# Batched matrix product of a with b transposed, via bfloat16 tiles

A Trainium2 kernel in Tile, and a series of changes to it. Each change is traced through the code, then its result is given.

The sixteen batches are handled as eight pairs; tile `n` is the pair's `a` (even `n`) or `b` (odd `n`), loaded into slot `n % NL` of `ld`, and gpsimd turns each landed tile into one count of `s_go`. Vector casts the two halves of K into `ha`, `wa`, `hb` and `wb`, tensor transposes 128-wide blocks into the PSUM buffer `tp`, and scalar and vector copy these out to `ta` and `tb`. Tensor multiplies them into `ps`, scalar copies `ps` into slot `n % NO` of `ob`, and sync stores each batch once `s_out` allows it. Before scalar refills an `ob` slot it waits for `landed(n - NO)`, the completion count of the slot's earlier store. All of this stands in a critical section ordered by hand-written semaphores; only the closing transfer of the last rows stands outside, where `TileContext` makes the waits.

## The reference

~~~python
import numpy as np
def setup_inputs():
    batch, m, k, n = 16, 512, 512, 512
    return {
        "a": np.random.randn(batch, m, k).astype(np.float32),
        "b": np.random.randn(batch, n, k).astype(np.float32),
    }
def reference(a: np.ndarray, b: np.ndarray) -> np.ndarray:
    return np.matmul(a, b.transpose(0, 2, 1)).astype(np.float32)
import numpy as _np_drawn
_drawn = setup_inputs
def setup_inputs():
    _np_drawn.random.seed(41569602)
    return _drawn()
~~~

## The kernel

This version passes the check below.

~~~python
from contextlib import ExitStack
import concourse.bass as bass
import concourse.tile as tile
from concourse import bass_utils, mybir
from concourse._compat import with_exitstack
from concourse.masks import make_identity
@with_exitstack
def kernel_body(
    ctx: ExitStack,
    tc: tile.TileContext,
    a: bass.AP,
    b: bass.AP,
    out: bass.AP,
):
    nc = tc.nc
    P = 128
    batch, M, K = a.shape
    _, N, _ = b.shape
    J = M // P
    KO = K // P
    HP = P // 2
    HK = K // 2
    pairs = batch // 2
    f32 = mybir.dt.float32
    bf16 = mybir.dt.bfloat16
    NL = 7
    NO = 7
    def sbuf(name, shape, dtype):
        return ctx.enter_context(nc.sbuf_tensor(name, shape, dtype))
    def sem(name):
        return tc.alloc_semaphore(name)
    with tc.tile_critical(no_gpsimd_drain=True):
        ident = sbuf("ident", [P, P], bf16)
        one = sbuf("one", [P, 1], f32)
        ld = sbuf("ld", [P, NL, 2 * J, K], f32)
        ha, wa, hb, wb = (
            sbuf(name, [P, 2 * J, HK], bf16) for name in ("ha", "wa", "hb", "wb")
        )
        ta = sbuf("ta", [P, KO, 2 * J * P], bf16)
        tb = sbuf("tb", [P, KO, 2 * J * P], bf16)
        ob = sbuf("ob", [P, NO, J, N], f32)
        tp = ctx.enter_context(nc.psum_tensor("tp", [P, 4, 2 * J, P], bf16))
        ps = ctx.enter_context(nc.psum_tensor("ps", [P, 4, N], f32))
        s_set = sem("s_set")
        s_ld = [sem(f"s_ld{i}") for i in range(NL)]
        s_st = [sem(f"s_st{i}") for i in range(NO)]
        s_go = sem("s_go")
        s_wa = sem("s_wa")
        s_wb = sem("s_wb")
        s_ca = sem("s_ca")
        s_cb = sem("s_cb")
        s_da = sem("s_da")
        s_ta = sem("s_ta")
        s_tb = sem("s_tb")
        s_ea = sem("s_ea")
        s_eb = sem("s_eb")
        s_mm = sem("s_mm")
        s_pv = sem("s_pv")
        s_out = sem("s_out")
        nc.gpsimd.memset(ident[:], 0.0).then_inc(s_set, 1)
        nc.gpsimd.wait_ge(s_set, 1)
        nc.gpsimd.affine_select(
            out=ident[:], in_=ident[:], compare_op=mybir.AluOpType.not_equal, fill=1.0,
            base=0, pattern=[[-1, P]], channel_multiplier=1,
        ).then_inc(s_set, 1)
        def load(n, engine):
            u, slot = n // 2, n % NL
            src = (a if n % 2 == 0 else b)[2 * u:2 * u + 2].rearrange(
                "e (p j) k -> (e p) j k", j=2 * J
            )
            engine.dma_start(ld[:, slot], src).then_inc(s_ld[slot], 16)
        def landed(n):
            return s_st[n % NO], 16 * (n // NO + 1)
        def store(n, lo=0, hi=J):
            return nc.sync.dma_start(
                out[n].rearrange("(p j) n -> p j n", j=J)[:, lo:hi], ob[:, n % NO, lo:hi]
            )
        load(0, nc.scalar)
        load(1, nc.sync)
        for n in range(2, NL):
            load(n, nc.scalar)
        for n in range(2 * pairs):
            nc.gpsimd.wait_ge(s_ld[n % NL], 16 * (n // NL + 1)).then_inc(s_go, 1)
        nc.sync.wait_ge(s_ld[0], 32)
        for n in range(batch):
            nc.sync.wait_ge(s_out, n + 1)
            store(n, hi=J if n < batch - 1 else J - 1).then_inc(landed(n)[0], 16)
        def taker(engine):
            return lambda s, n: engine.wait_ge(s, n).then_inc(s, -n)
        dve = nc.vector.engine
        take = taker(nc.vector)
        nc.vector.nop().then_inc(s_eb, 2)
        nc.vector.nop().then_inc(s_da, 1)
        nc.vector.wait_ge(s_set, 2)
        with nc.Fori(0, pairs, engines=[dve]) as u:
            for x, (h, w, s_c, s_w) in enumerate(
                ((ha, wa, s_ca, s_wa), (hb, wb, s_cb, s_wb))
            ):
                src = ld[:, bass.ds((u * 2 + x) % NL, 1)].rearrange("p o j k -> p (o j) k")
                take(s_go, 1)
                if x == 0:
                    take(s_da, 1)
                nc.vector.tensor_copy(out=h[:, :J, :], in_=src[:, :J, :HK])
                nc.vector.tensor_copy(
                    out=h[:, J:, :], in_=src[:, J:, :HK]
                ).then_inc(s_c, 1)
                nc.vector.tensor_copy(out=w[:], in_=src[:, :, HK:]).then_inc(s_w, 1)
            for ko in range(KO):
                if ko == 0:
                    take(s_wa, 1)
                    take(s_da, 1)
                    nc.vector.tensor_copy(out=ha[:], in_=wa[:]).then_inc(s_ca, 1)
                take(s_tb, 1)
                if ko == 1:
                    take(s_wb, 1)
                    nc.vector.tensor_copy(out=hb[:], in_=wb[:]).then_inc(s_cb, 1)
                nc.vector.tensor_copy(
                    out=tb[:, ko, :],
                    in_=tp[:, 2 + ko % 2].rearrange("k j p -> k (j p)"),
                ).then_inc(s_eb, 1)
        act = nc.scalar.engine
        nc.scalar.nop().then_inc(s_ea, 2)
        nc.scalar.copy(out=one[:], in_=nc.const_aps.tensor(1.0, (P, 1), f32))
        for u in range(pairs):
            for ko in range(KO):
                nc.scalar.wait_ge(s_ta, KO * u + ko + 1)
                for e in range(2):
                    c = nc.scalar.copy(
                        out=ta[:, ko, e * J * P:(e + 1) * J * P].rearrange(
                            "k (j p h) -> k j p h", j=J, h=2
                        ),
                        in_=tp[:, ko % 2, :, e * HP:(e + 1) * HP].rearrange(
                            "k (h j) p -> k j p h", h=2
                        ),
                    )
                c.then_inc(s_ea, 1)
            for n in (2 * u + NL, 2 * u + NL + 1):
                if n < 2 * pairs:
                    load(n, nc.scalar)
            for e in range(2):
                n = 2 * u + e
                if n >= NO:
                    nc.scalar.wait_ge(*landed(n - NO))
                for j in range(J):
                    nc.scalar.wait_ge(s_mm, J * n + j + 1)
                    c = nc.scalar.copy(
                        out=ob[:, n % NO, j, :].rearrange("m (p j) -> m p j", j=2 * J),
                        in_=ps[:, j, :].rearrange("m (j p) -> m p j", j=2 * J),
                    )
                    if e == 0:
                        c.then_inc(s_pv, 1)
                    elif j in (0, J - 1):
                        c.then_inc(s_out, 1)
        pe = nc.tensor.engine
        take = taker(nc.tensor)
        with nc.Fori(0, pairs, engines=[pe]):
            with nc.Fori(0, 2, engines=[pe]):
                for x, (h, s_c, s_t, s_e) in enumerate(
                    ((ha, s_ca, s_ta, s_ea), (hb, s_cb, s_tb, s_eb))
                ):
                    take(s_c, 1)
                    for g in range(2):
                        take(s_e, 1)
                        for j in range(2 * J):
                            t = nc.tensor.transpose(
                                tp[:, 2 * x + g, j, :], h[:, j, g * P:(g + 1) * P], ident[:]
                            )
                            if x == 1 and g == 0 and j == 0:
                                t.then_inc(s_da, 1)
                        t.then_inc(s_t, 1)
            for e in range(2):
                for jj in range(0, J, 2):
                    if e == 1:
                        take(s_pv, 2)
                    for kk in range(0, KO, 2):
                        for j in (jj, jj + 1):
                            for ko in (kk, kk + 1):
                                if (e, jj, j) == (0, 0, 0) and ko >= 2:
                                    nc.tensor.wait_ge(s_ea, ko - 1)
                                    nc.tensor.wait_ge(s_eb, ko - 1)
                                t = nc.tensor.matmul(
                                    ps[:, j, :],
                                    ta[:, ko, (e * J + j) * P:(e * J + j + 1) * P],
                                    tb[:, ko, :].rearrange("k (j p) -> k j p", j=2 * J)[
                                        :, :, e * HP:(e + 1) * HP
                                    ],
                                    start=(ko == 0),
                                    stop=(ko == KO - 1),
                                )
                            if kk == KO - 2:
                                t.then_inc(s_mm, 1)
    with tc.tile_critical(sync_engine=act, no_gpsimd_drain=True):
        for n in range(batch - NO, batch):
            nc.scalar.wait_ge(*landed(n))
    waits = nc.cur_bb.bb.instructions[-1]
    last = store(batch - 1, lo=J - 1)
    tc.add_manual_dep(
        last.ins,
        waits.name,
        mybir.DependencyInfo(mybir.DependencyClass.NoSync, mybir.DependencyReason.DATA),
        reason="order of issue",
    )
_INS = ['a', 'b']
_OUTS = [((16, 512, 512), 'float32')]
def kernel(**inputs):
    import numpy as _np
    import concourse.bacc as _bacc
    import concourse.tile as _tile
    from concourse import mybir as _mybir
    from concourse.bass_utils import run_bass_kernel_spmd as _run
    nc = _bacc.Bacc("TRN2", target_bir_lowering=False, num_devices=1)
    arrays, args = {}, []
    for name in _INS:
        a = _np.ascontiguousarray(inputs[name])
        if a.dtype.kind in "iu":
            a = a.astype(_np.int64)
        arrays[f"in_{name}_dram"] = a
        args.append(nc.dram_tensor(f"in_{name}_dram", a.shape, _mybir.dt.from_np(a.dtype), kind="ExternalInput").ap())
    for i, (shape, dtype) in enumerate(_OUTS):
        dt = _mybir.dt.from_np(_np.dtype(dtype))
        args.append(nc.dram_tensor(f"out_{i}_dram", shape, dt, kind="ExternalOutput").ap())
    with _tile.TileContext(nc) as tc:
        kernel_body(tc, *args)
    r = _run(nc, [arrays], core_ids=[0])
    got = tuple(r.results[0][f"out_{i}_dram"] for i in range(len(_OUTS)))
    return got[0]
~~~

## The check

Each version is built for the chip and then run in the instruction-level simulator with its race detector on. The run must end, and the outputs must be finite and agree with the reference within bounds. A version can fail by a data race (a PSUM bank conflict among them), a semaphore race, a deadlock, NaN or inf, wrong values, a read of memory that it has not written, or a refusal by the build. The simulator fills memory that was never written with NaN and refuses most reads of bytes that still belong to an earlier tile. Tile gives a tile its slot at its first write; tiles of one tag take their slots in the order in which the code first writes them, while other ready work may be reordered; a deadlock over slots is found when the kernel is built.

## Change 1, to the kernel above

~~~diff
--- before.py
+++ after.py
@@ -25,6 +25,7 @@
     bf16 = mybir.dt.bfloat16
     NL = 7
     NO = 7
+    X = 11
     def sbuf(name, shape, dtype):
         return ctx.enter_context(nc.sbuf_tensor(name, shape, dtype))
     def sem(name):
@@ -39,6 +40,7 @@
         ta = sbuf("ta", [P, KO, 2 * J * P], bf16)
         tb = sbuf("tb", [P, KO, 2 * J * P], bf16)
         ob = sbuf("ob", [P, NO, J, N], f32)
+        turn = sbuf("turn", [P, 2, 16], f32)
         tp = ctx.enter_context(nc.psum_tensor("tp", [P, 4, 2 * J, P], bf16))
         ps = ctx.enter_context(nc.psum_tensor("ps", [P, 4, N], f32))
         s_set = sem("s_set")
@@ -57,6 +59,8 @@
         s_mm = sem("s_mm")
         s_pv = sem("s_pv")
         s_out = sem("s_out")
+        s_x = sem("s_x")
+        s_y = sem("s_y")
         nc.gpsimd.memset(ident[:], 0.0).then_inc(s_set, 1)
         nc.gpsimd.wait_ge(s_set, 1)
         nc.gpsimd.affine_select(
@@ -71,9 +75,10 @@
             engine.dma_start(ld[:, slot], src).then_inc(s_ld[slot], 16)
         def landed(n):
             return s_st[n % NO], 16 * (n // NO + 1)
-        def store(n, lo=0, hi=J):
-            return nc.sync.dma_start(
-                out[n].rearrange("(p j) n -> p j n", j=J)[:, lo:hi], ob[:, n % NO, lo:hi]
+        def store(n, lo=0, hi=J, step=1, part=slice(0, P), engine=nc.sync):
+            rows = slice(lo, hi, step)
+            return engine.dma_start(
+                out[n].rearrange("(p j) n -> p j n", j=J)[part, rows], ob[part, n % NO, rows]
             )
         load(0, nc.scalar)
         load(1, nc.sync)
@@ -81,10 +86,24 @@
             load(n, nc.scalar)
         for n in range(2 * pairs):
             nc.gpsimd.wait_ge(s_ld[n % NL], 16 * (n // NL + 1)).then_inc(s_go, 1)
+        nc.gpsimd.wait_ge(s_out, X + 1)
+        for i in range(4):
+            nc.gpsimd.dma_start(
+                turn[:5], a[0, :5, :64].rearrange("p (x k) -> p x k", x=2)[:, :, :16]
+            ).then_inc(s_y, 16)
+            for part in (slice(20 + i, 32, 4), slice(96 + i, P, 4)):
+                store(X, step=J - 1, part=part, engine=nc.gpsimd).then_inc(s_y, 16)
         nc.sync.wait_ge(s_ld[0], 32)
         for n in range(batch):
             nc.sync.wait_ge(s_out, n + 1)
-            store(n, hi=J if n < batch - 1 else J - 1).then_inc(landed(n)[0], 16)
+            if n != X:
+                store(n, hi=J if n < batch - 1 else J - 1).then_inc(landed(n)[0], 16)
+                continue
+            store(n, lo=1, hi=J - 1).then_inc(landed(n)[0], 16)
+            store(n, step=J - 1, part=slice(32, 96)).then_inc(s_x, 16)
+            for i in range(4):
+                store(n, step=J - 1, part=slice(i, 16, 4)).then_inc(s_x, 16)
+            store(n, step=J - 1, part=slice(16, 20)).then_inc(s_x, 16)
         def taker(engine):
             return lambda s, n: engine.wait_ge(s, n).then_inc(s, -n)
         dve = nc.vector.engine
@@ -190,6 +209,8 @@
                             if kk == KO - 2:
                                 t.then_inc(s_mm, 1)
     with tc.tile_critical(sync_engine=act, no_gpsimd_drain=True):
+        nc.scalar.wait_ge(s_x, 16 * 6)
+        nc.scalar.wait_ge(s_y, 16 * 12)
         for n in range(batch - NO, batch):
             nc.scalar.wait_ge(*landed(n))
     waits = nc.cur_bb.bb.instructions[-1]
~~~

The store of batch 11 is cut into pieces issued from the sync and gpsimd queues, interleaved with four small loads into `turn`, with `s_x` and `s_y` counting completions. Two things are to be checked: whether the pieces together write every row of `out[X]` once, and whether successive writes of `turn[:5]` are ordered against each other.

For batch 11 sync writes rows 1 and 2 of every partition with `lo=1, hi=J - 1`; the pieces with `step=J - 1` take rows 0 and 3. Sync's cover partitions 32 to 95, 0 to 15 and 16 to 19. Gpsimd's `slice(20 + i, 32, 4)` and `slice(96 + i, P, 4)` cover 20 to 31 and 96 to 127 over four passes. Each row of `out[X]` is written once.

All four small loads write `turn[:5]` and are issued from gpsimd with two stores between neighbours. Each adds 16 to `s_y`, but the only wait on `s_y` is scalar's, for 192, in the closing section. The Trainium skill, "DMA: Bandwidth & Descriptors", states that two DMAs on one engine and queue are not ordered in their writes; only a waited completion semaphore orders them.

So the load of pass 1 may write `turn[:5]` while that of pass 0 is still writing: a data race. All four bring the same elements of `a[0]` and nothing reads `turn`, so a chip's outputs would not be harmed.

Verdict: it fails with a data race.

Result: the version failed with a data race.

~~~text
RaceCondition: Single-core race (core 0)
WRITE(turn) without proper synchronization with prior op WRITE(turn) that updates s_y to 16, but this WRITE only waited on s_y >= 0. Both are SDMA packets (numbered per (queue, engine) ring, over the whole run, in the order their producers registered them): prior is packets on SWDGE queue 0 (qPoolDynamic) engines 0,1,2,3,4 (#0 on engine 0); current is packets on SWDGE queue 0 (qPoolDynamic) engines 0,1,2,3,4 (#3 on engine 0): same ring (engine 0), but no packet from #0 up to (not including) #3 carries DMB or WB, and a bit on the later packet itself orders nothing before it. Remedy: DMB or WB o [cut]
[cut]
~~~

## Change 2, to the kernel above

~~~diff
--- before.py
+++ after.py
@@ -25,6 +25,8 @@
     bf16 = mybir.dt.bfloat16
     NL = 7
     NO = 7
+    EARLY = 8
+    SW = 5
     def sbuf(name, shape, dtype):
         return ctx.enter_context(nc.sbuf_tensor(name, shape, dtype))
     def sem(name):
@@ -71,10 +73,11 @@
             engine.dma_start(ld[:, slot], src).then_inc(s_ld[slot], 16)
         def landed(n):
             return s_st[n % NO], 16 * (n // NO + 1)
-        def store(n, lo=0, hi=J):
-            return nc.sync.dma_start(
-                out[n].rearrange("(p j) n -> p j n", j=J)[:, lo:hi], ob[:, n % NO, lo:hi]
-            )
+        def store(n):
+            nc.sync.wait_ge(s_out, n + 1)
+            nc.sync.dma_start(
+                out[n].rearrange("(p j) n -> p j n", j=J), ob[:, n % NO]
+            ).then_inc(landed(n)[0], 16)
         load(0, nc.scalar)
         load(1, nc.sync)
         for n in range(2, NL):
@@ -82,9 +85,8 @@
         for n in range(2 * pairs):
             nc.gpsimd.wait_ge(s_ld[n % NL], 16 * (n // NL + 1)).then_inc(s_go, 1)
         nc.sync.wait_ge(s_ld[0], 32)
-        for n in range(batch):
-            nc.sync.wait_ge(s_out, n + 1)
-            store(n, hi=J if n < batch - 1 else J - 1).then_inc(landed(n)[0], 16)
+        for n in range(batch - 1):
+            store(n)
         def taker(engine):
             return lambda s, n: engine.wait_ge(s, n).then_inc(s, -n)
         dve = nc.vector.engine
@@ -190,10 +192,12 @@
                             if kk == KO - 2:
                                 t.then_inc(s_mm, 1)
     with tc.tile_critical(sync_engine=act, no_gpsimd_drain=True):
-        for n in range(batch - NO, batch):
+        for n in range(batch - NO, batch - 1):
             nc.scalar.wait_ge(*landed(n))
     waits = nc.cur_bb.bb.instructions[-1]
-    last = store(batch - 1, lo=J - 1)
+    last = nc.sync.dma_start(
+        out[batch - 1].rearrange("(p j) n -> p j n", j=J), ob[:, (batch - 1) % NO]
+    )
     tc.add_manual_dep(
         last.ins,
         waits.name,
~~~

The last batch is stored whole after the final critical section instead of in two parts, and `store` now does its own wait and increment. Two things are to be checked: whether the last store reads `ob[:, (batch - 1) % NO]` only after scalar has filled all `J` rows, and whether the closing `landed` waits cover every store that increments `s_st`.

Scalar fills `ob[:, 1]` for batch 15 inside the first critical section. Sync's stores there end with batch 14, so sync itself waits for no more than `s_out >= 15`. The last `nc.sync.dma_start` stands outside both critical sections, where `TileContext` tracks reads and writes and makes the waits. To it the first section is one unit that writes `ob`, and the last store reads `ob`. That read after write puts the store behind the end of the section, with all four row copies of batch 15 done. The `NoSync` edge adds only an order of issue.

`store` adds 16 to `s_st[n % NO]` for batches 0 to 14. Slot 0 takes batches 0, 7 and 14, and `landed(14)` asks for 48. Slots 2 to 6 take two stores each, and `landed(9)` to `landed(13)` ask for 32. Slot 1 takes batches 1 and 8, and scalar waited for `landed(8)`, 32, before it filled batch 15. Every counted store is covered, and nothing rewrites slot 1 while the last store reads it.

Verdict: it passes the check.

Result: the version passed the check.

## Change 3, to the kernel above

~~~diff
--- before.py
+++ after.py
@@ -29,20 +29,31 @@
         return ctx.enter_context(nc.sbuf_tensor(name, shape, dtype))
     def sem(name):
         return tc.alloc_semaphore(name)
+    ld = sbuf("ld", [P, NL, 2 * J, K], f32)
+    ob = sbuf("ob", [P, NO, J, N], f32)
+    s_ld = [sem(f"s_ld{i}") for i in range(NL)]
+    def load(n, engine):
+        u, slot = n // 2, n % NL
+        src = (a if n % 2 == 0 else b)[2 * u:2 * u + 2].rearrange(
+            "e (p j) k -> (e p) j k", j=2 * J
+        )
+        return engine.dma_start(ld[:, slot], src)
+    nc.scalar.dma_start(ob[:, 5:7].rearrange("p a j k -> p (a j) k"), a[0:2].rearrange("e (p j) k -> (e p) j k", j=2*J))
+    with tc.tile_critical(no_gpsimd_drain=True):
+        load(1, nc.sync).then_inc(s_ld[1], 16)
+        for n in range(2, NL):
+            load(n, nc.scalar).then_inc(s_ld[n], 16)
     with tc.tile_critical(no_gpsimd_drain=True):
         ident = sbuf("ident", [P, P], bf16)
         one = sbuf("one", [P, 1], f32)
-        ld = sbuf("ld", [P, NL, 2 * J, K], f32)
         ha, wa, hb, wb = (
             sbuf(name, [P, 2 * J, HK], bf16) for name in ("ha", "wa", "hb", "wb")
         )
         ta = sbuf("ta", [P, KO, 2 * J * P], bf16)
         tb = sbuf("tb", [P, KO, 2 * J * P], bf16)
-        ob = sbuf("ob", [P, NO, J, N], f32)
         tp = ctx.enter_context(nc.psum_tensor("tp", [P, 4, 2 * J, P], bf16))
         ps = ctx.enter_context(nc.psum_tensor("ps", [P, 4, N], f32))
         s_set = sem("s_set")
-        s_ld = [sem(f"s_ld{i}") for i in range(NL)]
         s_st = [sem(f"s_st{i}") for i in range(NO)]
         s_go = sem("s_go")
         s_wa = sem("s_wa")
@@ -63,25 +74,18 @@
             out=ident[:], in_=ident[:], compare_op=mybir.AluOpType.not_equal, fill=1.0,
             base=0, pattern=[[-1, P]], channel_multiplier=1,
         ).then_inc(s_set, 1)
-        def load(n, engine):
-            u, slot = n // 2, n % NL
-            src = (a if n % 2 == 0 else b)[2 * u:2 * u + 2].rearrange(
-                "e (p j) k -> (e p) j k", j=2 * J
-            )
-            engine.dma_start(ld[:, slot], src).then_inc(s_ld[slot], 16)
         def landed(n):
             return s_st[n % NO], 16 * (n // NO + 1)
         def store(n, lo=0, hi=J):
             return nc.sync.dma_start(
                 out[n].rearrange("(p j) n -> p j n", j=J)[:, lo:hi], ob[:, n % NO, lo:hi]
             )
-        load(0, nc.scalar)
-        load(1, nc.sync)
-        for n in range(2, NL):
-            load(n, nc.scalar)
         for n in range(2 * pairs):
-            nc.gpsimd.wait_ge(s_ld[n % NL], 16 * (n // NL + 1)).then_inc(s_go, 1)
-        nc.sync.wait_ge(s_ld[0], 32)
+            if n == 0:
+                nc.gpsimd.nop().then_inc(s_go, 1)
+            else:
+                nc.gpsimd.wait_ge(s_ld[n % NL], 16 * ((n - 1) // NL + 1)).then_inc(s_go, 1)
+        nc.sync.wait_ge(s_ld[0], 16)
         for n in range(batch):
             nc.sync.wait_ge(s_out, n + 1)
             store(n, hi=J if n < batch - 1 else J - 1).then_inc(landed(n)[0], 16)
@@ -136,7 +140,7 @@
                 c.then_inc(s_ea, 1)
             for n in (2 * u + NL, 2 * u + NL + 1):
                 if n < 2 * pairs:
-                    load(n, nc.scalar)
+                    load(n, nc.scalar).then_inc(s_ld[n % NL], 16)
             for e in range(2):
                 n = 2 * u + e
                 if n >= NO:
~~~

The early loads and the `ld` and `ob` allocations move ahead of the main critical section, and the transfer of `a[0:2]` targets `ob[:, 5:7]` without an explicit semaphore. Two things are to be checked: whether the `s_ld` thresholds match the increments each slot now receives, and whether `ld[:, 0]` holds `a[0:2]` when vector first copies from it.

Slot 0 of `s_ld` now receives 16 from tile 7 and 16 from tile 14, as the first transfer names no semaphore. The formula `16 * ((n - 1) // NL + 1)` gives 16 for n = 7 and 32 for n = 14, and sync's wait for 16 is tile 7. Slot 1 receives tiles 1, 8 and 15 against 16, 32 and 48; slots 2 to 6 receive two loads against 16 and 32. The thresholds match.

The transfer of `a[0:2]` writes `ob[:, 5:7]`. The early critical section loads tiles 1 to 6, into slots 1 to 6 of `ld`. The first writer of `ld[:, 0]` is tile 7, which scalar issues in pair 0 after its four `s_ta` waits, and these need tensor's transposes of vector's copies.

Gpsimd's `nop` gives the first `s_go`, and vector's `src` for `u = 0`, `x = 0` is slot `(0 * 2 + 0) % 7`, which is 0. Vector's first copy therefore reads `ld[:, 0]` before anything has written it.

Verdict: it reads memory that it has not written, or goes out of bounds.

Result: the version read memory that it had not written, or went out of bounds.

~~~text
RuntimeError: Attempt to read data for sbuf tensor ld (id: 6) accessed memory that's uninitialized
~~~

## Change 4, to the kernel above

~~~diff
--- before.py
+++ after.py
@@ -25,6 +25,7 @@
     bf16 = mybir.dt.bfloat16
     NL = 7
     NO = 7
+    X = 1
     def sbuf(name, shape, dtype):
         return ctx.enter_context(nc.sbuf_tensor(name, shape, dtype))
     def sem(name):
@@ -39,6 +40,7 @@
         ta = sbuf("ta", [P, KO, 2 * J * P], bf16)
         tb = sbuf("tb", [P, KO, 2 * J * P], bf16)
         ob = sbuf("ob", [P, NO, J, N], f32)
+        turn = sbuf("turn", [5, 2, 2, 16], f32)
         tp = ctx.enter_context(nc.psum_tensor("tp", [P, 4, 2 * J, P], bf16))
         ps = ctx.enter_context(nc.psum_tensor("ps", [P, 4, N], f32))
         s_set = sem("s_set")
@@ -57,6 +59,8 @@
         s_mm = sem("s_mm")
         s_pv = sem("s_pv")
         s_out = sem("s_out")
+        s_x = sem("s_x")
+        s_y = sem("s_y")
         nc.gpsimd.memset(ident[:], 0.0).then_inc(s_set, 1)
         nc.gpsimd.wait_ge(s_set, 1)
         nc.gpsimd.affine_select(
@@ -70,10 +74,15 @@
             )
             engine.dma_start(ld[:, slot], src).then_inc(s_ld[slot], 16)
         def landed(n):
-            return s_st[n % NO], 16 * (n // NO + 1)
+            return s_st[n % NO], 16 * (n // NO + (n % NO not in (X, X + 1)))
         def store(n, lo=0, hi=J):
             return nc.sync.dma_start(
                 out[n].rearrange("(p j) n -> p j n", j=J)[:, lo:hi], ob[:, n % NO, lo:hi]
+            )
+        def store_two(engine, lo, hi, rows=slice(0, J)):
+            return engine.dma_start(
+                out[X:X + 2].rearrange("e (p j) n -> p e j n", j=J)[lo:hi, :, rows],
+                ob[lo:hi, X % NO:X % NO + 2, rows],
             )
         load(0, nc.scalar)
         load(1, nc.sync)
@@ -81,10 +90,25 @@
             load(n, nc.scalar)
         for n in range(2 * pairs):
             nc.gpsimd.wait_ge(s_ld[n % NL], 16 * (n // NL + 1)).then_inc(s_go, 1)
+            if n == NL:
+                nc.gpsimd.wait_ge(s_out, X + 2)
+                for i, parts in enumerate(((32, 62), (62, 63, 64))):
+                    nc.gpsimd.dma_start(
+                        turn[:, i], a[0, :5, :64].rearrange("p (x k) -> p x k", x=2)[:, :, :16]
+                    ).then_inc(s_y, 16)
+                    for lo, hi in zip(parts, parts[1:]):
+                        for j in range(i + 1):
+                            store_two(
+                                nc.gpsimd, lo, hi, slice(j, J, i + 1)
+                            ).then_inc(s_y, 16)
         nc.sync.wait_ge(s_ld[0], 32)
         for n in range(batch):
             nc.sync.wait_ge(s_out, n + 1)
-            store(n, hi=J if n < batch - 1 else J - 1).then_inc(landed(n)[0], 16)
+            if n == X + 1:
+                for lo, hi in ((0, 32), (64, P)):
+                    store_two(nc.sync, lo, hi).then_inc(s_x, 16)
+            elif n != X:
+                store(n, hi=J if n < batch - 1 else J - 1).then_inc(landed(n)[0], 16)
         def taker(engine):
             return lambda s, n: engine.wait_ge(s, n).then_inc(s, -n)
         dve = nc.vector.engine
@@ -139,7 +163,10 @@
                     load(n, nc.scalar)
             for e in range(2):
                 n = 2 * u + e
-                if n >= NO:
+                if n == X + NO:
+                    nc.scalar.wait_ge(s_x, 16 * 2)
+                    nc.scalar.wait_ge(s_y, 16 * 7)
+                elif n >= NO and n != X + 1 + NO:
                     nc.scalar.wait_ge(*landed(n - NO))
                 for j in range(J):
                     nc.scalar.wait_ge(s_mm, J * n + j + 1)
~~~

Batches 1 and 2 are stored together in partition pieces from sync and gpsimd, counted by `s_x` and `s_y`, with two small loads into `turn`. Two things are to be checked: whether `landed` matches the increments `s_st[1]` and `s_st[2]` still receive, and whether scalar's waits on `s_x` and `s_y` cover every piece before `ob` slots 1 and 2 are rewritten.

Batches 1 and 2 no longer add to `s_st`, so `s_st[1]` receives 16 from store 8 and 16 from store 15, and `s_st[2]` receives 16 from store 9. For these slots `landed` drops the added one: `landed(8)` is 16, `landed(9)` is 16 and `landed(15)` is 32. Store 15 needs `s_out >= 16`, so only store 8 can meet scalar's wait for 16 before batch 15.

Sync's two pieces cover partitions 0 to 31 and 64 to 127 and give `s_x` 32. Gpsimd's cover 32 to 61 whole, then 62 and 63 in two row sets each; with two loads into separate halves of `turn` that is seven transfers, 112 on `s_y`. Scalar waits for 32 and 112 before batch 8 rewrites slot 1. Batch 9 rewrites slot 2 later in the same queue, and every piece carried both batches.

Gpsimd gives `s_go` for tile 7 before it waits for `s_out >= 3`. Pairs 0 to 3 have their tiles by then, so `s_out` reaches 3 in pair 1.

Verdict: it passes the check.

Result: the version passed the check.

## Change 5, on top of change 4

~~~diff
--- before.py
+++ after.py
@@ -74,7 +74,7 @@
             )
             engine.dma_start(ld[:, slot], src).then_inc(s_ld[slot], 16)
         def landed(n):
-            return s_st[n % NO], 16 * (n // NO + (n % NO not in (X, X + 1)))
+            return s_st[n % NO], 16 * (n // NO + 1)
         def store(n, lo=0, hi=J):
             return nc.sync.dma_start(
                 out[n].rearrange("(p j) n -> p j n", j=J)[:, lo:hi], ob[:, n % NO, lo:hi]
~~~

`landed` returns to one threshold formula for all slots, while batches 1 and 2 keep reporting through `s_x` and `s_y`. Two things are to be checked: whether `s_st[1]` can reach `landed(8)` before scalar fills `ob` for batch 15, and whether `s_st[2]` receives enough increments for the final wait on `landed(9)`.

In the version it starts from, batches 1 and 2 add to `s_x` and `s_y` only, so `s_st[1]` gets 16 from store 8 and 16 from `store(15, hi=J - 1)`. `landed(8)` is now `16 * (8 // 7 + 1)`, which is 32. Scalar waits for it after finishing batch 14 and before the first copy of batch 15, when `s_st[1]` stands at 16.

The missing 16 must come from store 15 on sync. Store 14 stands ahead of it and waits for `s_out >= 15`. The fifteenth count is given by scalar's copy of batch 15 with `j == 0`, right behind scalar's wait, and `s_out` stays at 14. So sync waits for scalar's copy, and scalar waits for a store behind sync's wait: the circle is closed.

`s_st[2]` receives only 16, from store 9, while `landed(9)` asks for 32. The closing section would hold there as well, but scalar stops at batch 15 and never gets that far.

Verdict: it deadlocks.

Result: the version deadlocked.

~~~text
DeadlockException: Deadlock detected!
simulate(): machine quiescent with 5 timeline(s) still parked — deadlock:
  Core 0: SP waits for ACT, ACT waits for SP.
  The program has branches, so an instruction said to be still to come may never run.
  Core 0: SP is stuck at I-123 (DMACopy, kernel.py:79): s_out (Sem127) is 14 and must be >= 15. ACT I-395 (TensorCopy, kernel.py:173) would add 1, but comes 1 instruction after I-394, where ACT is stuck; 1 more instruction would add to it.
  Core 0: ACT is stuck at I-394 (EventSemaphore, just before kernel.py:173): s_st1 (Sem109) is 16 and must be >= 32. SP I-125 (DMACopy, kernel.py:79) would add 16, but comes 1 instruction after I-123, where SP is stuck.
[cut]
~~~

## Change 6, on top of change 4

~~~diff
--- before.py
+++ after.py
@@ -104,11 +104,7 @@
         nc.sync.wait_ge(s_ld[0], 32)
         for n in range(batch):
             nc.sync.wait_ge(s_out, n + 1)
-            if n == X + 1:
-                for lo, hi in ((0, 32), (64, P)):
-                    store_two(nc.sync, lo, hi).then_inc(s_x, 16)
-            elif n != X:
-                store(n, hi=J if n < batch - 1 else J - 1).then_inc(landed(n)[0], 16)
+            store(n, hi=J if n < batch - 1 else J - 1).then_inc(landed(n)[0], 16)
         def taker(engine):
             return lambda s, n: engine.wait_ge(s, n).then_inc(s, -n)
         dve = nc.vector.engine
~~~

Sync again stores every batch whole, while gpsimd's pieces for batches 1 and 2 and scalar's waits stay as they were. Two things are to be checked: whether partitions 32 to 63 of `out[X:X + 2]` are written without two unordered writers, and whether `s_x` receives the 32 counts that scalar waits for.

Sync now issues `store(1)` after `s_out >= 2` and `store(2)` after `s_out >= 3`, each over all 128 partitions, adding to `s_st[1]` and `s_st[2]`. Gpsimd still waits for `s_out >= 3` and issues `store_two(nc.gpsimd, 32, 62, ...)`, then the pieces of partitions 62 and 63, all over batches 1 and 2.

Partitions 32 to 61 of `out[1]` thus have two writers on two queues. `s_out` counts scalar's copies into `ob`, not a landed store, and gpsimd waits on no `s_st`. Nothing orders DMAs of different queues but a waited completion semaphore, so gpsimd's piece can write while `store(1)` is still writing: a data race on `out`. Both carry the same bytes of `ob`.

A second fault lies behind it. Nothing adds to `s_x`, while scalar waits for 32 there before batch 8, so it would stop for good. The overlapping writes are issued around pair 1 and that wait stands in pair 4, so the race is met first.

Verdict: it fails with a data race.

Result: the version failed with a data race.

~~~text
RaceCondition: Single-core race (core 0)
WRITE(out_0_dram) without proper synchronization with prior op WRITE(out_0_dram) that updates s_st1 to 16, but this WRITE only waited on s_st1 >= 0. Both are SDMA packets (numbered per (queue, engine) ring, over the whole run, in the order their producers registered them): prior is packets on HWDGE queue of SP (qSPDynamicHW) engines 0,1,2,3,4,5,6,7,8,9,10,11,12,13,14,15 (#2 on engine 0); current is packets on SWDGE queue 0 (qPoolDynamic) engines 0,1,2,3,5,6,7,8,9,10,11,12,13,14,15 (#1 on engine 0): different DMA queues, and nothing but a waited semaphore orders packets across queues. Remedy: w [cut]
[cut]
~~~

## Change 7, on top of change 4

~~~diff
--- before.py
+++ after.py
@@ -40,7 +40,7 @@
         ta = sbuf("ta", [P, KO, 2 * J * P], bf16)
         tb = sbuf("tb", [P, KO, 2 * J * P], bf16)
         ob = sbuf("ob", [P, NO, J, N], f32)
-        turn = sbuf("turn", [5, 2, 2, 16], f32)
+        turn = sbuf("turn", [5, 2, 16], f32)
         tp = ctx.enter_context(nc.psum_tensor("tp", [P, 4, 2 * J, P], bf16))
         ps = ctx.enter_context(nc.psum_tensor("ps", [P, 4, N], f32))
         s_set = sem("s_set")
@@ -90,17 +90,15 @@
             load(n, nc.scalar)
         for n in range(2 * pairs):
             nc.gpsimd.wait_ge(s_ld[n % NL], 16 * (n // NL + 1)).then_inc(s_go, 1)
-            if n == NL:
+            if n == NL + 1:
                 nc.gpsimd.wait_ge(s_out, X + 2)
-                for i, parts in enumerate(((32, 62), (62, 63, 64))):
-                    nc.gpsimd.dma_start(
-                        turn[:, i], a[0, :5, :64].rearrange("p (x k) -> p x k", x=2)[:, :, :16]
-                    ).then_inc(s_y, 16)
-                    for lo, hi in zip(parts, parts[1:]):
-                        for j in range(i + 1):
-                            store_two(
-                                nc.gpsimd, lo, hi, slice(j, J, i + 1)
-                            ).then_inc(s_y, 16)
+                nc.gpsimd.dma_start(
+                    turn[:], a[0, :5, :64].rearrange("p (x k) -> p x k", x=2)[:, :, :16]
+                ).then_inc(s_y, 16)
+                store_two(nc.gpsimd, 32, 62).then_inc(s_y, 16)
+                for p in (62, 63):
+                    for j in range(2):
+                        store_two(nc.gpsimd, p, p + 1, slice(j, J, 2)).then_inc(s_y, 16)
         nc.sync.wait_ge(s_ld[0], 32)
         for n in range(batch):
             nc.sync.wait_ge(s_out, n + 1)
@@ -165,7 +163,7 @@
                 n = 2 * u + e
                 if n == X + NO:
                     nc.scalar.wait_ge(s_x, 16 * 2)
-                    nc.scalar.wait_ge(s_y, 16 * 7)
+                    nc.scalar.wait_ge(s_y, 16 * 6)
                 elif n >= NO and n != X + 1 + NO:
                     nc.scalar.wait_ge(*landed(n - NO))
                 for j in range(J):
~~~

Gpsimd's share of the batch 1 and 2 store moves one iteration later and uses a single load into a smaller `turn`, with the `s_y` wait lowered to six transfers. Two things are to be checked: whether gpsimd's later position lets those stores be issued without a circular wait with scalar, and whether exactly six transfers increment `s_y`.

Gpsimd's block now stands at `n == NL + 1`, behind its wait for tile 8. Scalar issues tiles 7 and 8 in pair 0, so that wait needs nothing later than pair 0. When gpsimd then waits for `s_out >= 3` it has given nine counts of `s_go`, for tiles 0 to 8. `s_out` reaches 3 in pair 1, which needs only tiles 0 to 3. The pieces are then issued without waiting for their landing, and gpsimd goes on to tile 9, which pair 4 needs. Scalar's wait on `s_y` comes in pair 4, before batch 8, so no circle forms.

On `s_y` the transfers are one load into `turn[:]`, one piece for partitions 32 to 61, and two row sets, 0 and 2 then 1 and 3, for each of partitions 62 and 63. That is 1 + 1 + 4 = 6, and scalar waits for `16 * 6`, the full count. Sync's two pieces still give `s_x` its 32 and cover the other partitions. `turn` has one writer.

Verdict: it passes the check.

Result: the version passed the check.

## Change 8, to the kernel above

~~~diff
--- before.py
+++ after.py
@@ -29,10 +29,22 @@
         return ctx.enter_context(nc.sbuf_tensor(name, shape, dtype))
     def sem(name):
         return tc.alloc_semaphore(name)
+    ld = sbuf("ld", [P, NL, 2 * J, K], f32)
+    s_ld = [sem(f"s_ld{i}") for i in range(NL)]
+    def load(n, engine):
+        u, slot = n // 2, n % NL
+        src = (a if n % 2 == 0 else b)[2 * u:2 * u + 2].rearrange(
+            "e (p j) k -> (e p) j k", j=2 * J
+        )
+        return engine.dma_start(ld[:, slot], src)
+    load(0, nc.scalar)
+    with tc.tile_critical(no_gpsimd_drain=True):
+        load(1, nc.sync).then_inc(s_ld[1], 16)
+        for n in range(2, NL):
+            load(n, nc.scalar).then_inc(s_ld[n], 16)
     with tc.tile_critical(no_gpsimd_drain=True):
         ident = sbuf("ident", [P, P], bf16)
         one = sbuf("one", [P, 1], f32)
-        ld = sbuf("ld", [P, NL, 2 * J, K], f32)
         ha, wa, hb, wb = (
             sbuf(name, [P, 2 * J, HK], bf16) for name in ("ha", "wa", "hb", "wb")
         )
@@ -42,7 +54,6 @@
         tp = ctx.enter_context(nc.psum_tensor("tp", [P, 4, 2 * J, P], bf16))
         ps = ctx.enter_context(nc.psum_tensor("ps", [P, 4, N], f32))
         s_set = sem("s_set")
-        s_ld = [sem(f"s_ld{i}") for i in range(NL)]
         s_st = [sem(f"s_st{i}") for i in range(NO)]
         s_go = sem("s_go")
         s_wa = sem("s_wa")
@@ -63,25 +74,18 @@
             out=ident[:], in_=ident[:], compare_op=mybir.AluOpType.not_equal, fill=1.0,
             base=0, pattern=[[-1, P]], channel_multiplier=1,
         ).then_inc(s_set, 1)
-        def load(n, engine):
-            u, slot = n // 2, n % NL
-            src = (a if n % 2 == 0 else b)[2 * u:2 * u + 2].rearrange(
-                "e (p j) k -> (e p) j k", j=2 * J
-            )
-            engine.dma_start(ld[:, slot], src).then_inc(s_ld[slot], 16)
         def landed(n):
             return s_st[n % NO], 16 * (n // NO + 1)
         def store(n, lo=0, hi=J):
             return nc.sync.dma_start(
                 out[n].rearrange("(p j) n -> p j n", j=J)[:, lo:hi], ob[:, n % NO, lo:hi]
             )
-        load(0, nc.scalar)
-        load(1, nc.sync)
-        for n in range(2, NL):
-            load(n, nc.scalar)
         for n in range(2 * pairs):
-            nc.gpsimd.wait_ge(s_ld[n % NL], 16 * (n // NL + 1)).then_inc(s_go, 1)
-        nc.sync.wait_ge(s_ld[0], 32)
+            if n == 0:
+                nc.gpsimd.nop().then_inc(s_go, 1)
+            else:
+                nc.gpsimd.wait_ge(s_ld[n % NL], 16 * ((n - 1) // NL + 1)).then_inc(s_go, 1)
+        nc.sync.wait_ge(s_ld[0], 16)
         for n in range(batch):
             nc.sync.wait_ge(s_out, n + 1)
             store(n, hi=J if n < batch - 1 else J - 1).then_inc(landed(n)[0], 16)
@@ -136,7 +140,7 @@
                 c.then_inc(s_ea, 1)
             for n in (2 * u + NL, 2 * u + NL + 1):
                 if n < 2 * pairs:
-                    load(n, nc.scalar)
+                    load(n, nc.scalar).then_inc(s_ld[n % NL], 16)
             for e in range(2):
                 n = 2 * u + e
                 if n >= NO:
~~~

The first load is issued outside any critical section without an explicit semaphore, the next six move to an earlier critical section, and the `s_ld` thresholds are recounted. Two things are to be checked: whether vector's first read of `ld[:, 0]` is ordered after `load(0)` has landed, and whether every `s_ld` wait matches the increments its slot receives.

`load(0, nc.scalar)` stands outside every critical section. There `TileContext` records its write of `ld`, gives the transfer a semaphore and makes later users of `ld` wait. The main critical section reads `ld` and counts as one unit, so it starts after load 0 has landed. Gpsimd's `nop`, which gives the first `s_go`, and vector's copy from slot 0 both lie inside that section.

Tile 0 no longer adds to `s_ld[0]`, so that slot receives 16 from tile 7 and 16 from tile 14. Gpsimd asks for `16 * (6 // 7 + 1)`, 16, and `16 * (13 // 7 + 1)`, 32. Sync's wait for 16 is again tile 7. Slot 1 receives tiles 1, 8 and 15, and the formula gives 16, 32 and 48. Slots 2 to 6 receive two tiles each against 16 and 32.

Tiles 1 to 6 add in the early section and tiles 7 to 15 in scalar's loop, each through one explicit `then_inc`, so every slot gets exactly what is waited for.

Verdict: it passes the check.

Result: the version passed the check.

## Change 9, to the kernel above

~~~diff
--- before.py
+++ after.py
@@ -25,6 +25,7 @@
     bf16 = mybir.dt.bfloat16
     NL = 7
     NO = 7
+    X = 11
     def sbuf(name, shape, dtype):
         return ctx.enter_context(nc.sbuf_tensor(name, shape, dtype))
     def sem(name):
@@ -39,6 +40,7 @@
         ta = sbuf("ta", [P, KO, 2 * J * P], bf16)
         tb = sbuf("tb", [P, KO, 2 * J * P], bf16)
         ob = sbuf("ob", [P, NO, J, N], f32)
+        turn = sbuf("turn", [P, 4, 2, 16], f32)
         tp = ctx.enter_context(nc.psum_tensor("tp", [P, 4, 2 * J, P], bf16))
         ps = ctx.enter_context(nc.psum_tensor("ps", [P, 4, N], f32))
         s_set = sem("s_set")
@@ -57,6 +59,8 @@
         s_mm = sem("s_mm")
         s_pv = sem("s_pv")
         s_out = sem("s_out")
+        s_x = sem("s_x")
+        s_y = sem("s_y")
         nc.gpsimd.memset(ident[:], 0.0).then_inc(s_set, 1)
         nc.gpsimd.wait_ge(s_set, 1)
         nc.gpsimd.affine_select(
@@ -71,9 +75,10 @@
             engine.dma_start(ld[:, slot], src).then_inc(s_ld[slot], 16)
         def landed(n):
             return s_st[n % NO], 16 * (n // NO + 1)
-        def store(n, lo=0, hi=J):
-            return nc.sync.dma_start(
-                out[n].rearrange("(p j) n -> p j n", j=J)[:, lo:hi], ob[:, n % NO, lo:hi]
+        def store(n, lo=0, hi=J, step=1, part=slice(0, P), engine=nc.sync):
+            rows = slice(lo, hi, step)
+            return engine.dma_start(
+                out[n].rearrange("(p j) n -> p j n", j=J)[part, rows], ob[part, n % NO, rows]
             )
         load(0, nc.scalar)
         load(1, nc.sync)
@@ -81,10 +86,24 @@
             load(n, nc.scalar)
         for n in range(2 * pairs):
             nc.gpsimd.wait_ge(s_ld[n % NL], 16 * (n // NL + 1)).then_inc(s_go, 1)
+        nc.gpsimd.wait_ge(s_out, X + 1)
+        for i in range(4):
+            nc.gpsimd.dma_start(
+                turn[:5, i], a[0, :5, :64].rearrange("p (x k) -> p x k", x=2)[:, :, :16]
+            ).then_inc(s_y, 16)
+            for part in (slice(20 + i, 32, 4), slice(96 + i, P, 4)):
+                store(X, step=J - 1, part=part, engine=nc.gpsimd).then_inc(s_y, 16)
         nc.sync.wait_ge(s_ld[0], 32)
         for n in range(batch):
             nc.sync.wait_ge(s_out, n + 1)
-            store(n, hi=J if n < batch - 1 else J - 1).then_inc(landed(n)[0], 16)
+            if n != X:
+                store(n, hi=J if n < batch - 1 else J - 1).then_inc(landed(n)[0], 16)
+                continue
+            store(n, lo=1, hi=J - 1).then_inc(landed(n)[0], 16)
+            store(n, step=J - 1, part=slice(32, 96)).then_inc(s_x, 16)
+            for i in range(4):
+                store(n, step=J - 1, part=slice(i, 16, 4)).then_inc(s_x, 16)
+            store(n, step=J - 1, part=slice(16, 20)).then_inc(s_x, 16)
         def taker(engine):
             return lambda s, n: engine.wait_ge(s, n).then_inc(s, -n)
         dve = nc.vector.engine
@@ -190,6 +209,8 @@
                             if kk == KO - 2:
                                 t.then_inc(s_mm, 1)
     with tc.tile_critical(sync_engine=act, no_gpsimd_drain=True):
+        nc.scalar.wait_ge(s_x, 16 * 6)
+        nc.scalar.wait_ge(s_y, 16 * 12)
         for n in range(batch - NO, batch):
             nc.scalar.wait_ge(*landed(n))
     waits = nc.cur_bb.bb.instructions[-1]
~~~

Batch 11's store is cut into pieces on the sync and gpsimd queues, interleaved with four small loads into separate sections of `turn`, counted by `s_x` and `s_y`. Two things are to be checked: whether the pieces cover every row of `out[X]` without overlap, and whether the final thresholds on `s_x` and `s_y` equal the transfers that increment them.

Sync's `lo=1, hi=J - 1` store writes rows 1 and 2 of all partitions and adds to `s_st[4]`. The pieces with `step=J - 1` write rows 0 and 3: sync's for partitions 32 to 95, 0 to 15 in four strided sets, and 16 to 19; gpsimd's for 20 to 31 and 96 to 127, each in four strided sets. The five ranges meet without overlap and make 128 partitions.

Sync adds to `s_x` 1 + 4 + 1 = 6 times, and scalar waits for `16 * 6`. Gpsimd makes four passes of one load and two stores, 12 transfers, and scalar waits for `16 * 12`. Both waits ask for the full count, so no part of it can stand in for a transfer that is still open. `landed(11)`, 32 on `s_st[4]`, covers stores 4 and 11.

The four loads write `turn[:5, i]`, four separate sections, so none touches another's bytes. Gpsimd waits for `s_out >= 12` only after all sixteen `s_go` counts, so no engine lacks a tile. Slot 4 of `ob` is not refilled after batch 11.

Verdict: it passes the check.

Result: the version passed the check.

## Change 10, on top of change 2

~~~diff
--- before.py
+++ after.py
@@ -25,8 +25,9 @@
     bf16 = mybir.dt.bfloat16
     NL = 7
     NO = 7
-    EARLY = 8
+    STORES = "SSSSOSOSOSSOOOOOO"
     SW = 5
+    LATE = {11: (8, 9), 13: (10, 11), 15: (12, 13)}
     def sbuf(name, shape, dtype):
         return ctx.enter_context(nc.sbuf_tensor(name, shape, dtype))
     def sem(name):
@@ -45,8 +46,10 @@
         ps = ctx.enter_context(nc.psum_tensor("ps", [P, 4, N], f32))
         s_set = sem("s_set")
         s_ld = [sem(f"s_ld{i}") for i in range(NL)]
-        s_st = [sem(f"s_st{i}") for i in range(NO)]
+        s_st = [sem(f"s_st{i}") for i in range(SW)]
         s_go = sem("s_go")
+        s_of = sem("s_of")
+        s_cd = sem("s_cd")
         s_wa = sem("s_wa")
         s_wb = sem("s_wb")
         s_ca = sem("s_ca")
@@ -65,28 +68,45 @@
             out=ident[:], in_=ident[:], compare_op=mybir.AluOpType.not_equal, fill=1.0,
             base=0, pattern=[[-1, P]], channel_multiplier=1,
         ).then_inc(s_set, 1)
-        def load(n, engine):
+        def load(n, engine=nc.sync):
             u, slot = n // 2, n % NL
             src = (a if n % 2 == 0 else b)[2 * u:2 * u + 2].rearrange(
                 "e (p j) k -> (e p) j k", j=2 * J
             )
+            if n >= NL:
+                nc.sync.wait_ge(s_cd, n - NL + 2)
             engine.dma_start(ld[:, slot], src).then_inc(s_ld[slot], 16)
         def landed(n):
-            return s_st[n % NO], 16 * (n // NO + 1)
+            if n < STORES.count("S"):
+                return s_st[n % SW], 16 * (n // SW + 1)
+            slot = (n - STORES.count("S") + 2) % NL
+            return s_ld[slot], 16 * (len(range(slot, 2 * pairs, NL)) + 1 + (n - STORES.count("S") >= NL))
         def store(n):
-            nc.sync.wait_ge(s_out, n + 1)
-            nc.sync.dma_start(
+            engine = nc.gpsimd if n < STORES.count("S") else nc.sync
+            engine.wait_ge(s_out, n + 1)
+            engine.dma_start(
                 out[n].rearrange("(p j) n -> p j n", j=J), ob[:, n % NO]
             ).then_inc(landed(n)[0], 16)
-        load(0, nc.scalar)
-        load(1, nc.sync)
+        load(0)
+        load(1, nc.scalar)
         for n in range(2, NL):
-            load(n, nc.scalar)
+            load(n)
         for n in range(2 * pairs):
-            nc.gpsimd.wait_ge(s_ld[n % NL], 16 * (n // NL + 1)).then_inc(s_go, 1)
-        nc.sync.wait_ge(s_ld[0], 32)
-        for n in range(batch - 1):
-            store(n)
+            nc.sync.wait_ge(s_ld[n % NL], 16 * (n // NL + 1)).then_inc(s_go, 1)
+            if n > 0 and n + NL - 1 < 2 * pairs:
+                load(n + NL - 1)
+            for m in LATE.get(n, ()):
+                store(m)
+        store(batch - 2)
+        n_st = n_of = 0
+        nc.gpsimd.wait_ge(s_ld[0], 32)
+        for what in STORES:
+            if what == "S":
+                store(n_st)
+                n_st += 1
+            else:
+                nc.gpsimd.wait_ge(*landed(n_of)).then_inc(s_of, 1)
+                n_of += 1
         def taker(engine):
             return lambda s, n: engine.wait_ge(s, n).then_inc(s, -n)
         dve = nc.vector.engine
@@ -102,7 +122,9 @@
                 take(s_go, 1)
                 if x == 0:
                     take(s_da, 1)
-                nc.vector.tensor_copy(out=h[:, :J, :], in_=src[:, :J, :HK])
+                nc.vector.tensor_copy(
+                    out=h[:, :J, :], in_=src[:, :J, :HK]
+                ).then_inc(s_cd, 1)
                 nc.vector.tensor_copy(
                     out=h[:, J:, :], in_=src[:, J:, :HK]
                 ).then_inc(s_c, 1)
@@ -121,11 +143,16 @@
                     in_=tp[:, 2 + ko % 2].rearrange("k j p -> k (j p)"),
                 ).then_inc(s_eb, 1)
         act = nc.scalar.engine
+        take = taker(nc.scalar)
         nc.scalar.nop().then_inc(s_ea, 2)
+        nc.scalar.nop().then_inc(s_of, NO)
         nc.scalar.copy(out=one[:], in_=nc.const_aps.tensor(1.0, (P, 1), f32))
-        for u in range(pairs):
+        with nc.Fori(0, pairs, engines=[act]) as u:
             for ko in range(KO):
-                nc.scalar.wait_ge(s_ta, KO * u + ko + 1)
+                if ko < KO - 1:
+                    nc.scalar.wait_ge(s_ta, ko + 1)
+                else:
+                    take(s_ta, KO)
                 for e in range(2):
                     c = nc.scalar.copy(
                         out=ta[:, ko, e * J * P:(e + 1) * J * P].rearrange(
@@ -136,17 +163,16 @@
                         ),
                     )
                 c.then_inc(s_ea, 1)
-            for n in (2 * u + NL, 2 * u + NL + 1):
-                if n < 2 * pairs:
-                    load(n, nc.scalar)
             for e in range(2):
-                n = 2 * u + e
-                if n >= NO:
-                    nc.scalar.wait_ge(*landed(n - NO))
+                take(s_of, 1)
+                dst = ob[:, bass.ds((u * 2 + e) % NO, 1)].rearrange("m o j n -> m (o j) n")
                 for j in range(J):
-                    nc.scalar.wait_ge(s_mm, J * n + j + 1)
+                    if j < J - 1:
+                        nc.scalar.wait_ge(s_mm, j + 1)
+                    else:
+                        take(s_mm, J)
                     c = nc.scalar.copy(
-                        out=ob[:, n % NO, j, :].rearrange("m (p j) -> m p j", j=2 * J),
+                        out=dst[:, j, :].rearrange("m (p j) -> m p j", j=2 * J),
                         in_=ps[:, j, :].rearrange("m (j p) -> m p j", j=2 * J),
                     )
                     if e == 0:
~~~

Loads other than tile 1's move to sync, stores are split between gpsimd and sync, later stores share `s_ld`, and scalar's loop becomes a `Fori` gated by `s_of`. Two things are to be checked: whether each `landed` threshold is reached only when its own store has landed, and whether the `s_cd` wait in `load` holds until vector has finished reading the slot's previous tile.

Stores 0 to 7 add to five `s_st`; stores 5, 6 and 7 are the second users of slots 0, 1 and 2. In `STORES` gpsimd waits for `landed(0)` before store 5, `landed(1)` before store 6 and `landed(2)` before store 7, so one store per semaphore is in flight. Stores 8 to 14 add to `s_ld` slots 2 to 6, 0 and 1. `LATE` issues 8 and 9 after sync's wait for tile 11, 10 and 11 after tile 13, and 12 and 13 after tile 15, and `store(batch - 2)` issues 14 behind them, so sync has already waited for each slot's last load. Thresholds 48 and 64 then mean that store. Scalar starts with 7 counts of `s_of` and gets 9 more, one per landed store 0 to 8.

Load `n` refills the slot of tile `n - 7` after `s_cd >= n - 5`, that is, after the first copy of tile `n - 6`. The Trainium skill, "TensorE: Matmul & The Clock Gate", states that the vector queue is strict FIFO, so all three copies of tile `n - 7` came before. Sync gives that later tile's `s_go` before it waits, so no circle forms.

Verdict: it passes the check.

Result: the version passed the check.

## Change 11, on top of change 10

~~~diff
--- before.py
+++ after.py
@@ -122,9 +122,7 @@
                 take(s_go, 1)
                 if x == 0:
                     take(s_da, 1)
-                nc.vector.tensor_copy(
-                    out=h[:, :J, :], in_=src[:, :J, :HK]
-                ).then_inc(s_cd, 1)
+                nc.vector.tensor_copy(out=h[:, :J, :], in_=src[:, :J, :HK])
                 nc.vector.tensor_copy(
                     out=h[:, J:, :], in_=src[:, J:, :HK]
                 ).then_inc(s_c, 1)
~~~

Vector's first copy out of each `ld` tile no longer increments `s_cd`. Two things are to be checked: whether a refill of an `ld` slot is still ordered after vector's copies of the slot's earlier tile, and whether `s_cd` can reach the `n - NL + 2` that sync waits for in `load`.

The line that keeps a refill behind vector's reads is `nc.sync.wait_ge(s_cd, n - NL + 2)` in `load`, for tiles 7 and up. It is still there, so no refill is issued ahead of its count and no slot is overwritten early.

The removed `then_inc` was the only one on `s_cd`, in the version it starts from as well. Sync issues tiles 0 and 2 to 6, gives `s_go` for tiles 0 and 1, and at n = 1 calls `load(7)`, which waits for `s_cd >= 2`. `s_cd` stays at 0, and sync stops there.

Everything else then stops in turn. Vector casts tiles 0 and 1, finishes pair 0 and waits for a third count of `s_go`, which sync would give at n = 2. Tensor finishes pair 0 and waits for `s_ca` from vector. Scalar has taken its four counts of `s_ta` and waits for the next, from tensor. Gpsimd waits for `s_ld[0] >= 32` and has 16 from tile 0, as tile 7 is the load that sync cannot issue. No engine can move.

Verdict: it deadlocks.

Result: the version deadlocked.

~~~text
DeadlockException: Deadlock detected!
simulate(): machine quiescent with 11 timeline(s) still parked — deadlock:
  The program has branches, so an instruction said to be still to come may never run.
  Core 0: SP is stuck at I-72 (DMACopy, kernel.py:78): s_cd (Sem115) is 0 and must be >= 2. Nothing found on this core adds to it.
  Core 0: PL is stuck at I-118 (EventSemaphore, just before kernel.py:87): s_ld0 (Sem101) is 16 and must be >= 32. SP I-72 (DMACopy, kernel.py:78) would add 16, but SP is stuck at it; 2 more instructions would add to it.
  Core 0: ACT is stuck at I-184 (TensorCopy, kernel.py:155): s_ta (Sem121) is 0 and must be >= 1. PE I-234 (Matmult, kernel.py:191) adds 1 on each pass of its loop, and PE is stuck in that loop at I-225; 1 more instruction would add to it.
[cut]
~~~
